# A change to a kernel

A Trainium2 kernel in Tile. Each change is traced through the code before it is run; then its result is given, and at the end why.

## The inputs

From the reference program:

~~~python
D_MODEL = 1024
BATCH = 1
SEQ = 512
DEPTH = 2
D_FF = 4 * D_MODEL
EPS = 1e-6
NEG_BIG = -1e30
M_HEADS = 4
M_DIM = D_MODEL // 16
M_WIDTH = M_HEADS * M_DIM
M_CONV = 4
M_CHUNK = 128
A_HEADS = 4
A_DIM = D_MODEL // 16
A_WIDTH = A_HEADS * 2 * A_DIM
ROT_DIM = A_DIM // 4
ROPE_THETA = 500000.0
Q_BLOCK = 128
H_HEADS = 4
H_DK = D_MODEL // 16
H_DV = D_MODEL // 16
H_WIDTH = H_HEADS * H_DV
H_CHUNK = 64
D_MIX = M_WIDTH + A_WIDTH + H_WIDTH
M_COLS = 4 * M_WIDTH + 2 * M_HEADS
A_COLS = 3 * A_WIDTH
H_COLS = 4 * H_WIDTH
D_IN = M_COLS + A_COLS + H_COLS
N_A_LAYERS = DEPTH // 2
N_B_LAYERS = DEPTH - N_A_LAYERS
D_FF_2 = ((8 * D_MODEL // 3 + 255) // 256) * 256
N_FFN_PER_LAYER = 2
POOL_WINDOWS = (2, 4, 8, 16)
POOL_GROUPS = len(POOL_WINDOWS)
POOL_GROUP_DIM = D_MODEL // POOL_GROUPS
ATTN_GROUPS = ((128, 1), (512, 4), (2048, 16))
N_ATTN_GROUPS = len(ATTN_GROUPS)
HEAD_DIM = 64
HEADS_PER_GROUP = D_MODEL // (2 * HEAD_DIM)
O_WIDTH = HEADS_PER_GROUP * HEAD_DIM
def setup_inputs(seed=0):
    out = dict(first_inputs(seed))
    for name, value in second_inputs(seed + 1).items():
        if name != "x":
            out[name + "_2"] = value
    return out
def setup_inputs(seed=0):
    import zlib
    import numpy as np
    out = dict(_drawn_inputs(seed))
    spreads = {}
    factors = {'mlstm_norm_g': 22.603,
     'diff_q_norm_g': 4.649,
     'diff_k_norm_g': 4.394,
     'diff_subln_g': 4.06,
     'hgrn_lb_param': 2.904,
     'hgrn_norm_g': 24.03,
     'kv_norm_gain_2': 61.357,
     'norm2_g': 2.84,
     'pool_scale_2': 23.56,
     'norm_gain_2': 4.376}
    for name, (base, spread) in spreads.items():
        noise = np.random.default_rng([zlib.crc32(name.encode()), seed]).standard_normal(out[name].shape)
        drawn = base * np.exp(spread * noise) if base else spread * noise
        out[name] = __import__('jax').numpy.asarray(drawn.astype(out[name].dtype))
    for name, factor in factors.items():
        out[name] = (out[name] * factor).astype(out[name].dtype)
    return out
~~~

## The kernel

This version passes the check below. Parts that the changes do not touch are left out, as marked.

~~~python
import math
from contextlib import ExitStack, contextmanager
import concourse.bass as bass
import concourse.tile as tile
from concourse import mybir
F32 = mybir.dt.float32
F32R = mybir.dt.float32r
I32 = mybir.dt.int32
U8 = mybir.dt.uint8
AF = mybir.ActivationFunctionType
OP = mybir.AluOpType
AX = mybir.AxisListType
PSUM = bass.MemoryType.PSUM
T = 512
D = 1024
KD = D // 128
KP = 4
EPS = 1e-6
NEG = -1e30
MAGIC = 1.5 * 2.0 ** 23
NATURAL = [slice(c * 128, (c + 1) * 128) for c in range(4)]
BYCLASS = [slice(r, T, 4) for r in range(4)]
FULL = slice(0, T)
HALVES = [slice(0, T // 2), slice(T // 2, T)]
LEVELS = [64, 32, 16, 8, 4, 2, 1]
# ... lines 26 to 32 stand in the diff
        self.h, self.l, self.t0 = h, l, t0
    def at(self, k, tok):
        s = slice(tok.start - self.t0, tok.stop - self.t0, tok.step)
        return self.h[:, k, s], self.l[:, k, s]
class Norm:
    def __init__(self, r, R):
        self.r, self.R, self.acc, self.last = r, R, {}, {}
def go(stream):
# ... lines 41 to 45 left out
class Side:
    def __init__(self, stream):
        self.stream, self.done, self.value = stream, False, None
    def run(self):
        self.value = yield from self.stream
        self.done = True
    def join(self):
        while not self.done:
            yield 0.5
        return self.value
def weave(stream):
    live = [[0.0, stream]]
    while live:
# ... lines 59 to 64 left out
        if isinstance(y, Side):
            live.append([e[0], y.run()])
        else:
            e[0] += y
class Kern:
    def __init__(self, ctx, tc, d):
        self.tc, self.nc, self.d = tc, tc.nc, d
        p = lambda name, **kw: ctx.enter_context(tc.tile_pool(name=name, **kw))
        self.const = p("const", bufs=1)
        self.big = p("big", bufs=SLABS)
        self.wpool = p("wpool", bufs=1)
        self.tmp = p("tmp", bufs=1)
        self.mm = p("mm", bufs=3, space=PSUM)
        self.ax = p("ax", bufs=2, space=PSUM)
        self.hx = p("hx", bufs=2, space=PSUM)
        self.hold = p("hold", bufs=1, space=PSUM)
        self.dram = p("dram", bufs=1, space=bass.MemoryType.DRAM)
    @contextmanager
    def phase(self, name):
        with self.tc.tile_pool(name=name, bufs=1) as p:
            outer, self.ph = getattr(self, "ph", None), p
            yield p
            self.ph = outer
    def tt(self, tag, n=T, dt=F32):
        return self.tmp.tile([128, T], dt, name=tag, tag=tag, bufs=TMP[tag])[:, :n]
    def small(self, tag, shape, bufs=2):
        return self.tmp.tile(list(shape), F32, name=tag, tag=tag, bufs=bufs)
    def slab(self, name, dt=F32):
        return self.big.tile([128, 8 * T], dt, name=name, tag="slab", bufs=SLABS)
    def acts(self, name):
        return self.slab(name).rearrange("p (k t) -> p k t", k=8)
    def pair(self, name):
        return Pair(*(self.slab(name + x, F32R).rearrange("p (k t) -> p k t", k=8) for x in "hl"))
    def half_pair(self, name, tok):
        v = self.slab(name, F32R).rearrange("p (x k t) -> p x k t", x=2, k=8)
        return Pair(v[:, 0], v[:, 1], tok.start)
    def ps(self):
        return self.mm.tile([128, 512], F32, name="ps_mm", tag="mm")
# ... lines 103 to 106 left out
    def aux(self):
        return self.ax.tile([128, 512], F32, name="ps_ax", tag="ax")
    def setup(self):
# ... lines 110 to 112 left out
        ji = self.tt("t_up", 128, I32)
# ... lines 114 to 141 left out
    def g2(self, l, n):
        o = (l * 6 + n) * KD
        return self.colA[:, o:o + KD]
    def colb(self, which, l=0):
        o = {"norm1": 0, "norm2": 16, "kv": 32, "pool": 40, "conv": 48, "lb": 80}[which]
        n = {"norm1": 8, "norm2": 8, "kv": 8, "pool": 8, "conv": 16, "lb": 2}[which]
        return self.colB[:, o + l * n:o + (l + 1) * n]
    def piece(self, w, rows, c0, n=256):
# ... lines 150 to 170 left out
    def gemm_f(self, w, c0, X, ks=range(8), r0=0, n=256, tok=FULL):
        nc = self.nc
        nt = tok.stop - tok.start
        nm = n // 128
        banks = [self.ps() for _ in range(nm * nt // T or 1)]
        outs = [banks[m * nt // T][:, m * nt % T:m * nt % T + nt] for m in range(nm)]
        share = nt < T
        i = 0
        for seg in self.segments(ks):
            W = self.piece(w, [r0 + k for k in seg], c0, n)
            for m, ps in enumerate(outs):
                for a, k in enumerate(seg):
                    wh, wl = (x[:, a, m * 128:m * 128 + 128] for x in (W.h, W.l))
                    xh, xl = X.at(k, tok)
                    first = i + a == 0 and not (share and m)
                    last = i + a == len(ks) - 1 and not (share and m < nm - 1)
                    nc.tensor.matmul(ps, wh, xh, start=first, stop=False)
                    nc.tensor.matmul(ps, wh, xl, start=False, stop=False)
                    nc.tensor.matmul(ps, wl, xh, start=False, stop=last)
                yield len(seg) * 3 * nt / 2400
            i += len(seg)
        return list(enumerate(outs))
    def gemm_t(self, w, c0, X, toks, n=256):
        nc = self.nc
        banks = [self.ps() for _ in range(len(toks) // 2)]
        outs = [banks[c // 2][:, (c % 2) * n:(c % 2) * n + n] for c in range(len(toks))]
        for seg in self.segments(range(KD)):
            W = self.piece(w, seg, c0, n)
            for c, (ps, tok) in enumerate(zip(outs, toks)):
                for a, k in enumerate(seg):
                    xh, xl = X.at(k, tok)
                    wh, wl = W.h[:, a, :n], W.l[:, a, :n]
                    nc.tensor.matmul(ps, xh, wh, start=c % 2 == 0 and k == 0, stop=False)
                    nc.tensor.matmul(ps, xl, wh, start=False, stop=False)
                    nc.tensor.matmul(ps, xh, wl, start=False, stop=c % 2 == 1 and k == KD - 1)
                yield len(seg) * 3 * n / 2400
        return list(enumerate(outs))
    def split(self, X, k, src, tok=FULL, g=None):
        nc = self.nc
        h, l = X.at(k, tok)
        if g is None:
            nc.scalar.activation(h, src, AF.Copy)
            nc.vector.tensor_tensor(l, src, h.bitcast(F32), op=OP.subtract)
        else:
            nc.scalar.activation(h, src, AF.Copy, scale=g)
            nc.vector.scalar_tensor_tensor(l, src, g, h.bitcast(F32), op0=OP.mult, op1=OP.subtract)
    def norm(self, name):
        return Norm(self.small("r4_" + name, (128, 4)), self.tt("R"))
    def square(self, st, k, src, tok):
        nc = self.nc
        n, t0 = tok.stop - tok.start, tok.start
        sq = self.tt("sq_acc" if k == 0 else "sq", n)
        nc.scalar.activation(sq, src, AF.Square)
        if k == 0:
            st.acc[t0] = sq
        elif k == KD - 1:
            st.last[t0] = sq
        else:
            nc.gpsimd.tensor_tensor(st.acc[t0], st.acc[t0], sq, op=OP.add)
    def rstd(self, st, tok, out, by=None, times=None):
        nc = self.nc
        ps = self.aux()
# ... lines 233 to 240 left out
        r, ps = out[:, sl], ps[:, sl]
        if by is None:
            nc.vector.tensor_scalar(v, ps, 1.0 / D, EPS, op0=OP.mult, op1=OP.add)
        else:
            nc.vector.tensor_tensor(v, ps, by[:, sl], op=OP.mult)
            nc.vector.tensor_tensor(v, v, by[:, sl], op=OP.mult)
            nc.vector.tensor_scalar(v, v, 1.0 / D, EPS, op0=OP.mult, op1=OP.add)
# ... lines 248 to 252 left out
    def spread(self, r, R, tok):
        nc = self.nc
        ps = self.aux()
        for c in range(tok.start // 128, tok.stop // 128):
            nc.tensor.matmul(ps[:, NATURAL[c]], r[:, c:c + 1].to_broadcast([128, 128]), self.ident,
                             start=True, stop=True)
        nc.scalar.activation(R[:, tok], ps[:, tok], AF.Copy)
    def feed(self, X, nm, k, gains, tok):
        src = self.h[:, k, tok]
        self.split(X, k, src, tok, gains[:, k:k + 1])
        self.square(nm, k, src, tok)
    def finish(self, nm, tok):
        self.rstd(nm, tok, nm.r)
        self.spread(nm.r, nm.R, tok)
    def load_x(self, x, nxt):
        nc = self.nc
        self.h = self.acts("h")
        raws = []
        for c in range(4):
            raw = self.wpool.tile([128, KP, 256], F32, name="w_raw", bufs=WB[0]).rearrange("p a b -> p (a b)")
            for a in range(2):
                (nc.sync, nc.scalar)[a].dma_start(raw[:, a * 512:a * 512 + 512], x[c * 128:(c + 1) * 128, a * 512:a * 512 + 512])
            raws.append(raw)
        self.setup()
        X, nm = self.pair("X"), self.norm("pre")
        for x, tok in enumerate(HALVES):
            for kk in range(0, KD, 2):
                ps = self.aux()
# ... lines 281 to 287 left out
            self.finish(nm, tok)
        return X, nm
    def store_x(self, out, tok):
        nc = self.nc
        for c in range(tok.start // 128, tok.stop // 128):
            ov = self.slab("out")
            for half in range(2):
                ps = self.aux()
                for j in range(4):
                    nc.tensor.transpose(ps[:, NATURAL[j]], self.h[:, half * 4 + j, NATURAL[c]], self.ident)
                (nc.vector.tensor_copy(ov[:, :512], ps) if half == 0 else nc.scalar.activation(ov[:, 512:1024], ps, AF.Copy))
                nc.sync.dma_start(out[c * 128:(c + 1) * 128, half * 512:half * 512 + 512], ov[:, half * 512:half * 512 + 512])
    def down(self, w, j0, n, hid, consume, first=False, last=False, tok=FULL):
        for mp in range(KD // 2):
            for m, ps in (yield from self.gemm_f(w, mp * 256, hid, range(n), j0, tok=tok)):
                consume(first, last, mp * 2 + m, ps, tok)
    def relu2_ffn(self, start, proj, w_up, w_down, gains):
        nc = self.nc
        nxt = {}
        def up(j0, hid, s, tok):
            for m, ps in (yield from self.gemm_f(w_up, j0 * 128, X, tok=tok)):
                n = tok.stop - tok.start
                t, a = self.tt("t_up", n), self.tt("t_act", n)
                nc.vector.scalar_tensor_tensor(t, ps, 0.0, R[:, tok], op0=OP.max, op1=OP.mult)
                nc.scalar.activation(a, t, AF.Square)
                self.split(hid, s + m, a, tok)
        def consume(first, last, m, ps, tok):
            hm = self.h[:, m, tok]
            nc.vector.tensor_tensor(hm, hm, ps, op=OP.add)
            if last:
                self.feed(*nxt["X"], m, gains, tok)
        def part(tok):
# ... lines 320 to 322 left out
            yield from self.down(w_down, 0, 8, hid, consume, tok=tok)
        chunks = [(j, 8) for j in range(0, 32, 8)]
        yield from start()
        X, nm = yield from proj(HALVES[0])
        R = nm.R
# ... lines 328 to 331 left out
        for j, n in chunks[1:]:
            hid = self.pair("hid")
            for s in range(0, n, 2):
                yield from up(j + s, hid, s, FULL)
            if prev:
                yield from self.down(w_down, *prev, consume)
            prev = (j, n, hid)
        nxt["X"] = (self.pair("X"), self.norm("pre"))
# ... lines 340 to 346 stand in the diff
        def up(j0, hid, s, tok):
            n = tok.stop - tok.start
            ts = []
            for m, pg in (yield from self.gemm_f(w_gate, j0 * 128, X, tok=tok)):
                t = self.tt("t_up", n)
                nc.vector.tensor_tensor(t, pg, R[:, tok], op=OP.mult)
                nc.scalar.activation(t, t, AF.Silu)
                ts.append(t)
            for m, pu in (yield from self.gemm_f(w_up, j0 * 128, X, tok=tok)):
                a = self.tt("t_act", n)
                nc.vector.tensor_tensor(a, ts[m], pu, op=OP.mult)
                self.split(hid, s + m, a, tok)
        def consume(first, last, m, ps, tok):
            fm = f[0][:, m, tok]
            if first:
                nc.scalar.activation(fm, ps, AF.Copy)
            else:
                nc.vector.tensor_tensor(fm, fm, ps, op=OP.add)
            if last:
                self.square(pn, m, fm, tok)
        chunks = [(0, 8), (8, 8), (16, 6)]
        prev = None
        for j, n in chunks:
            hid = self.pair("hid")
            steps = [(s, FULL) for s in range(0, n, 2)]
            if j == 0:
# ... lines 373 to 378 stand in the diff
                yield from self.down(w_down, *prev, consume, first=prev[0] == 0)
            prev = (j, n, hid)
        pn = self.norm("post")
        for tok in HALVES:
            yield from self.down(w_down, *prev, consume, last=True, tok=tok)
            self.postnorm(f[0], pn, gain, tok, by=nm.r, times=0.5)
            after(tok)
    def postnorm(self, f, pn, gain, tok, by=None, times=None):
        nc = self.nc
# ... lines 388 to 396 stand in the diff
        def after(tok):
            if not got:
                got["X"], got["n"] = self.pair("X"), self.norm("pre")
            for k in range(KD):
                self.feed(got["X"], got["n"], k, gains, tok)
            if finish:
                self.finish(got["n"], tok)
        return (lambda: got["X"]), (lambda: got["n"]), after
    def out_proj(self, Y, w, gain, after, ks):
        nc = self.nc
        f, pn = self.acts("f"), self.norm("post")
        for tok in HALVES:
            for mp in range(KD // 2):
                for m, ps in (yield from self.gemm_f(w, mp * 256, Y, ks, tok=tok)):
                    fm = f[:, mp * 2 + m, tok]
                    nc.scalar.activation(fm, ps, AF.Copy)
                    self.square(pn, mp * 2 + m, fm, tok)
            self.postnorm(f, pn, gain, tok)
            after(tok)
    def first_consts(self):
        nc, c = self.nc, self.ph
        z = self.tt("t_up")
# ... lines 419 to 435 left out
        for hs in LEVELS:
# ... lines 437 to 447 left out
            nc.vector.tensor_tensor(blk[:, 0:1], blk[:, 0:1], blk[:, 1:2], op=OP.add)
            tf = self.tt("t_act")
# ... lines 450 to 456 left out
    def layer_consts(self, l):
        nc, c, d = self.nc, self.ph, self.d
        def row(name, ap, n):
            t = c.tile([128, n], F32, name="row_" + name) if name else self.tt("t_act", n)
            nc.gpsimd.dma_start(t, ap.to_broadcast([128, n]))
# ... lines 462 to 476 left out
        pr = self.tt("t_up", 128).rearrange("p (a d) -> p a d", a=2)
# ... lines 478 to 480 left out
        nc.vector.tensor_reduce(sm, pr, axis=AX.X, op=OP.add)
        nc.scalar.activation(sm, sm, AF.Exp)
        nc.vector.tensor_tensor(self.lam, sm[:, 0:1], sm[:, 1:2], op=OP.subtract)
        nc.vector.tensor_scalar(self.lam, self.lam, init, None, op0=OP.add)
        if l:
            p0, p1 = self.colb("lb", 0), self.colb("lb", 1)
# ... lines 487 to 500 left out
    def first_mixers(self, l, X, nm, gains):
        nc, d = self.nc, self.d
        self.layer_consts(l)
        W, Wo = d["w_in"][l], d["w_out"][l]
# ... lines 505 to 512 left out
        qk = self.slab("s_qk").rearrange("p (x k t) -> p x k t", x=2, k=4)
        order = [6, 7, 0, 1, 2, 3, 4, 5]
        got = []
        def heads(hds, tok):
            for hd in hds:
                yield from self.diff_head(hd, tok, qk[:, 0], qk[:, 1], v, mix[:, :, 256:768])
        yield from self.hgrn(l, W, X, nm, s1)
        H = Side(self.hgrn_heads(s1, s4, mix[:, :, 768:1024]))
        yield H
        am, em = yield from self.mlstm(l, W, X, nm, s2, mq)
        M = Side(self.mlstm_heads(am, em, s2, mq, mix[:, :, 0:256]))
        yield M
        sides = [H, M]
        for mp in range(2):
# ... lines 527 to 538 left out
        def proj(tok):
# ... lines 540 to 543 left out
            Y = self.half_pair("Y", tok)
# ... lines 545 to 589 left out
        for t, c0 in zip(og, (3336, 768)):
# ... lines 591 to 599 left out
    def mlstm(self, l, W, X, nm, s2, qk):
        nc, ph = self.nc, self.ph
        r, R = nm.r, nm.R
        cw = self.colb("conv", l)
        v1 = s2[:, 1024:2064].rearrange("p (c h d) -> p c h d", c=4, d=65)
        M = s2[:4, 3088:3600]
        gt = self.tt("sq")
        for _, ps in (yield from self.gemm_f(W, [(1024, 32, 0), (1028, 32, 32), (1060, 64, 64)], X, n=128)):
# ... lines 608 to 614 left out
        nc.scalar.activation(e, e, AF.Exp, scale=-1.0)
# ... lines 616 to 620 left out
        nc.vector.tensor_tensor_scan(M, one, a, 0.0, op0=OP.mult, op1=OP.max)
        nc.vector.tensor_tensor(b, b, M, op=OP.add)
# ... lines 623 to 631 left out
        for mp in range(2):
            for m, ps in (yield from self.gemm_f(W, mp * 256, X)):
                kt = mp * 2 + m
# ... lines 635 to 646 left out
        for c, ps in (yield from self.gemm_t(W, 512, X, NATURAL)):
            nc.scalar.activation(v1[:, c, :, 0:64], ps.rearrange("p (h d) -> p h d", d=64), AF.Copy,
                                 scale=r[:, c:c + 1])
        return am, em
    def mlstm_heads(self, am, em, s2, qk, mix):
        nc = self.nc
        v1 = s2[:, 1024:2064].rearrange("p (c h d) -> p c h d", c=4, d=65)
        M = s2[:4, 3088:3600]
        for hd in range(4):
# ... lines 656 to 678 left out
            den = self.small("m_den", (128, 4))
# ... lines 680 to 685 left out
    def hgrn(self, l, W, X, nm, s1):
        nc, ph = self.nc, self.ph
        r, R = nm.r, nm.R
        q, k, B = (s1[:, i * 1024:i * 1024 + 1024].rearrange("p (m t) -> p m t", m=2) for i in range(3))
        v = s1[:, 3072:].rearrange("p (c x) -> p c x", c=4)
        for tok in HALVES:
# ... lines 692 to 694 left out
        for m, ps in (yield from self.gemm_f(W, 2824, X)):
# ... lines 696 to 729 left out
        for c, ps in (yield from self.gemm_t(W, 3080, X, NATURAL)):
            nc.scalar.activation(v[:, c], ps, AF.Copy, scale=r[:, c:c + 1])
    def hgrn_heads(self, s1, s4, mix):
        nc, ph = self.nc, self.ph
# ... lines 734 to 746 left out
        for m in range(2):
            qm, km, Bm, A = qs[:, m], ks[:, m], Bs[:, m], As[:, m]
            qk = self.tt("hE")
# ... lines 750 to 824 left out
    def diff_qkv(self, mp, W, X, nm, qk, v, room):
        nc = self.nc
        r = nm.r
        for x, c0, g in ((0, 1032, self.q_g), (1, 1544, self.k_g)):
            y = room[:, :, mp * 256:mp * 256 + 256]
            for c, ps in (yield from self.gemm_t(W, c0 + mp * 256, X, NATURAL)):
                nc.scalar.activation(y[:, c], ps, AF.Copy, scale=r[:, c:c + 1])
            ss = self.squares64(y)
            rr = self.small("rr16", (128, 16))
            self.mean_rstd(rr, ss, 64)
            for c in range(4):
                yc = y[:, c].rearrange("p (h d) -> p h d", d=64)
                nc.vector.tensor_tensor(yc, yc, rr[:, c * 4:c * 4 + 4, None].to_broadcast([128, 4, 64]), op=OP.mult)
                nc.gpsimd.tensor_tensor(yc, yc, g[:, None, :].to_broadcast([128, 4, 64]), op=OP.mult)
            y4 = y.rearrange("p c (h d) -> p c h d", d=64)
            y1, y2 = y4[:, :, :, 0:8], y4[:, :, :, 8:16]
            tb = self.tt("t_act").rearrange("p (i c h d) -> p i c h d", i=4, c=4, h=4)
            cb = self.rcos[:, :, None, :].to_broadcast([128, 4, 4, 8])
            sb = self.rsin[:, :, None, :].to_broadcast([128, 4, 4, 8])
# ... lines 844 to 846 left out
            nc.vector.tensor_tensor(y2, tb[:, 2], tb[:, 3], op=OP.add)
            for b in range(2):
                ps = self.aux()
                for c in range(4):
                    nc.tensor.transpose(ps[:, NATURAL[c]], y[:, c, b * 128:b * 128 + 128], self.ident)
                nc.scalar.activation(qk[:, x, mp * 2 + b], ps, AF.Copy)
        for c, ps in (yield from self.gemm_t(W, 2056 + mp * 256, X, NATURAL)):
            nc.scalar.activation(v[:, c, mp * 256:mp * 256 + 256], ps, AF.Copy, scale=r[:, c:c + 1])
    def diff_head(self, hd, tok, qT, kT, v, mix):
# ... lines 856 to 858 left out
        for i in range(i0, i0 + 2):
            n = (i + 1) * 128
            p = [self.ph.tile([128, T], F32, name=f"a_p{x}", bufs=2) for x in range(2)]
            st = self.small("a_st", (128, 2, 2))
            for x in range(2):
                hp = slice(x * 64, x * 64 + 64)
                ps = (self.aux, self.aux2)[x]()
                nc.tensor.matmul(ps[:, :n], qT[hp, hd, NATURAL[i]], kT[hp, hd, :n], start=True, stop=True)
                dg = ps[:, n - 128:n]
                nc.vector.tensor_tensor(dg, dg, self.m_own, op=OP.add)
                nc.vector.tensor_reduce(st[:, x, 0:1], ps[:, :n], axis=AX.X, op=OP.max)
                nc.vector.tensor_scalar(st[:, x, 0:1], st[:, x, 0:1], -1.0, None, op0=OP.mult)
                nc.scalar.activation(p[x][:, :n], ps[:, :n], AF.Exp, bias=st[:, x, 0:1], accum_out=st[:, x, 1:2])
            dn = self.small("a_dn", (128, 2))
# ... lines 873 to 876 left out
            pt = self.aux()
            for j in range(i + 1):
                nc.tensor.transpose(pt[:, NATURAL[j]], p[0][:, NATURAL[j]], self.ident)
            at = self.ph.tile([128, T], F32, name="a_t", bufs=2)
            nc.scalar.activation(at[:, :n], pt[:, :n], AF.Copy)
            for j in range(i + 1):
                nc.tensor.matmul(po[:, NATURAL[i - i0]], at[:, NATURAL[j]], v[:, j, hd * 128:hd * 128 + 128],
                                 start=j == 0, stop=j == i)
            yield COST["D"][i0 > 0]
        sq = self.ph.tile([128, T], F32, name="a_t", bufs=2)[:, :256]
        s2 = self.small("a_s2", (128, 2))
        r2 = self.small("a_r2", (128, 2))
        nc.scalar.activation(sq, po[:, :256], AF.Square)
        nc.vector.tensor_reduce(s2, sq.rearrange("p (c d) -> p c d", c=2), axis=AX.X, op=OP.add)
        self.mean_rstd(r2, s2, 128)
        for c in range(2):
            nc.vector.scalar_tensor_tensor(mix[:, i0 + c, hd * 128:hd * 128 + 128], po[:, NATURAL[c]], r2[:, c:c + 1],
                                           self.s_g, op0=OP.mult, op1=OP.mult)
    def rope_tables(self, c, positions, inv_freq):
        nc = self.nc
        pi = self.tt("t_up", dt=I32)
        nc.gpsimd.dma_start(pi, positions.to_broadcast([128, T]))
        inv = c.tile([128, 2], F32, name="inv_freq")
        nc.gpsimd.dma_start(inv, inv_freq)
        ang = self.tt("t_act")
        nc.vector.tensor_copy(ang, pi)
        nc.vector.tensor_scalar(ang, ang, inv[:, 0:1], None, op0=OP.mult)
        for unit, bits, parts in ((2 * math.pi * 4096, 7, 6), (2 * math.pi, 11, 4)):
            k = self.tt("sq")
            nc.vector.tensor_scalar(k, ang, 1.0 / unit, MAGIC, op0=OP.mult, op1=OP.add)
            nc.vector.tensor_scalar(k, k, MAGIC, None, op0=OP.subtract)
            rest = unit
            for _ in range(parts):
# ... lines 910 to 912 left out
                nc.vector.scalar_tensor_tensor(ang, k, -part, ang, op0=OP.mult, op1=OP.add)
        nc.vector.tensor_scalar(ang, ang, math.pi, -math.pi, op0=OP.min, op1=OP.max)
        ab = self.tt("sq")
        nc.vector.tensor_scalar(ab, ang, -1.0, None, op0=OP.mult)
        nc.vector.tensor_tensor(ab, ab, ang, op=OP.max)
        halfpi = c.tile([128, 1], F32, name="halfpi")
        nc.vector.memset(halfpi, math.pi / 2)
        self.cos = c.tile([128, T], F32, name="cos_t")
        self.sin = c.tile([128, T], F32, name="sin_t")
# ... lines 922 to 969 stand in the diff
        jm = self.tt("t_up", 128)
        self.m_own, self.m_prev, self.m_16 = (ph.tile([128, 128], F32, name="m_" + n) for n in ("own", "prev", "cls"))
        nc.vector.memset(jm, 0.0)
        for m, pat, cm in ((self.m_own, [[-1, 128]], 1), (self.m_prev, [[1, 128]], -1)):
            nc.gpsimd.affine_select(m, jm, pattern=pat, base=0, channel_multiplier=cm, compare_op=OP.is_ge, fill=NEG)
        nc.vector.memset(self.m_16, NEG)
        v = self.m_16.rearrange("p (a b) -> p a b", b=4)
        mod = self.small("mod4", (128, 4))
        sel = self.small("sel4", (128, 32))
        nc.vector.tensor_reduce(mod, self.ident.rearrange("p (a b) -> p b a", b=4), axis=AX.X, op=OP.max)
        ow = self.m_own.rearrange("p (a b) -> p a b", b=4)
# ... lines 981 to 1014 stand in the diff
        for half in range(2):
            ps = self.aux2()
            s = self.tt("t_up")
            p = self.tt("t_act")
            neg = self.small("neg2", (128, 2), 4)
            cols = []
            n = 0
            for i in (2 * half, 2 * half + 1):
                s0 = i - 1 if g == 0 and i else i
                w = (i + 1 - s0) * 128
                cols.append((i, s0, n, w))
                nc.tensor.matmul(ps[:, n:n + w], qt[hp, hd // 2, NATURAL[i]], kt[hp, hd // 2, s0 * 128:s0 * 128 + w],
                                 start=True, stop=True)
                f = rq[:, i:i + 1]
                own = self.m_16 if g == 2 else self.m_own
                if w == 256:
                    nc.vector.scalar_tensor_tensor(s[:, n:n + 128], ps[:, n:n + 128], f, self.m_prev, op0=OP.mult, op1=OP.add)
                o = n + w - 128
# ... lines 1033 to 1043 stand in the diff
            pt = self.tt("sq")
            nc.scalar.activation(pt[:, :n], pt_ps[:, :n], AF.Copy)
            for i, s0, o, w in cols:
                nb = w // 128
# ... lines 1048 to 1054 stand in the diff
    def reorder(self, src, out, n, back):
        nc = self.nc
        frm, to = (NATURAL, BYCLASS) if back else (BYCLASS, NATURAL)
        ps = self.aux()
        for c in range(4):
            nc.tensor.transpose(ps[:n, NATURAL[c]], src[:, c], self.ident)
        rows = self.tt("t_up")[:n]
        if back:
            nc.vector.tensor_copy(rows, ps[:n])
        else:
            nc.vector.tensor_copy(rows.rearrange("p (j r) -> p r j", r=4), ps[:n].rearrange("p (r j) -> p r j", r=4))
        pt = self.aux()
# ... lines 1067 to 1084 stand in the diff
            nc.vector.tensor_tensor(F[:, :, g], nat[:, :, g, 0], M, op=OP.subtract)
        nc.scalar.activation(F, F, AF.Exp)
        for g in range(3):
            if g == 0:
                nc.vector.tensor_tensor(den, F[:, :, g], nat[:, :, g, 1], op=OP.mult)
            else:
                nc.vector.tensor_tensor(t, F[:, :, g], nat[:, :, g, 1], op=OP.mult)
                nc.vector.tensor_tensor(den, den, t, op=OP.add)
# ... lines 1093 to 1114 stand in the diff
        P = self.pair("P")
        rc = self.small("rc", (128, 16))
        nc.gpsimd.iota(rc, pattern=[[1, 16]], base=1, channel_multiplier=0, allow_small_or_imprecise_dtypes=True)
# ... lines 1118 to 1126 stand in the diff
            w = 2 << g
            for m, u in enumerate(us[g]):
                s = u
                for j in range(g + 1):
                    n = 1 << j
                    s2 = self.ph.tile([128, T], F32, name="p_s", bufs=3)
                    nc.vector.tensor_copy(s2[:, :n], s[:, :n])
                    nc.vector.tensor_tensor(s2[:, n:], s[:, n:], s[:, :T - n], op=OP.add)
                    s = s2
                e = self.small("p_e", (128, 16))
                nc.vector.tensor_tensor(e[:, :w], s[:, :w], rc[:, :w], op=OP.mult)
                nc.vector.scalar_tensor_tensor(s[:, w:], s[:, w:], 1.0 / w, u[:, w:], op0=OP.mult, op1=OP.subtract)
                nc.vector.tensor_tensor(s[:, :w], e[:, :w], u[:, :w], op=OP.subtract)
                self.split(P, g * 2 + m, s)
        def mix(g):
            for m, ps in (yield from self.gemm_f(w_group.rearrange("g c d -> (g c) d"), 0, P, range(g * 2, g * 2 + 2))):
                k = g * 2 + m
                self.split(Y, k, ps, FULL, scale[:, k:k + 1])
        for tok in HALVES:
# ... lines 1146 to 1149 left out
        yield from enter(1, FULL)
        pool(1)
        yield from mix(3)
        yield from enter(0, FULL)
# ... lines 1154 to 1156 left out
        return Y
    def run(self, out):
        weave(self.steps(out))
    def steps(self, out):
        d = self.d
        out = out.rearrange("b t d -> (b t) d")
        X, nm = self.load_x(d["x"].rearrange("b t d -> (b t) d"), lambda: self.colb("norm1", 0))
        with self.phase("first"):
            self.first_consts()
            for l in range(2):
                halves = yield from self.first_mixers(l, X, nm, self.colb("norm2", l))
                X, nm = yield from self.relu2_ffn(*halves, d["w_up"][l], d["w_down"][l],
                                       self.colb("norm1", 1) if l == 0 else self.g2(0, 0))
        with self.phase("rope") as rope:
            self.rope_tables(rope, d["positions_2"], d["inv_freq"])
# ... lines 1172 to 1183 stand in the diff
                if l == 0:
# ... lines 1185 to 1190 stand in the diff
_INS = [
    "x", "norm1_g", "w_in", "mlstm_conv_w", "mlstm_gate_b", "mlstm_norm_g", "diff_q_norm_g", "diff_k_norm_g",
    "diff_lambda", "diff_subln_g", "hgrn_lb_param", "hgrn_norm_g", "w_out", "norm2_g", "w_up", "w_down",
    "positions_2", "norm_gain_2", "ffn_w_gate_2", "ffn_w_up_2", "ffn_w_down_2", "pool_w_in_2", "pool_w_group_2",
    "pool_scale_2", "pool_w_out_2", "kv_norm_gain_2", "w_k_2", "w_v_2", "attn_w_q_2", "attn_w_o_2",
]
def _tables():
    import numpy as np
# ... lines 1199 to 1204 left out
    ang = np.arange(T, dtype=f)[:, None] * inv8[None, :]
    return {"inv_freq": inv_freq, "rope_cos": np.cos(ang).astype(f), "rope_sin": np.sin(ang).astype(f)}
def kernel(**inputs):
# ... lines 1208 to 1216 left out
    out = nc.dram_tensor("out_0", (1, T, D), F32, kind="ExternalOutput").ap()
    with tile.TileContext(nc, schedule_with_timeline_sim=True) as tc, ExitStack() as ctx:
        Kern(ctx, tc, d).run(out)
    r = run_bass_kernel_spmd(nc, [arrays], core_ids=[0])
    return r.results[0]["out_0"]
~~~

## The check

Each version is built for the chip and then run in the instruction-level simulator with its race detector on. The run must end, and the outputs must be finite and agree with the reference within bounds. A version can fail by a data race, a semaphore race, a deadlock, NaN or inf, wrong values, a read of memory that it has not written, or a refusal by the build. The simulator fills memory that was never written with NaN and refuses most reads of bytes that still belong to an earlier tile. Tile gives a tile its slot at its first write; tiles of one tag take their slots in the order in which the code first writes them, while other ready work may be reordered; a deadlock over slots is found when the kernel is built.

## Change 1, to the kernel above

~~~diff
--- before.py
+++ after.py
@@ -26,7 +26,7 @@
 SLABS = 8
 WB = (3, 2, 2)
 EARLY = (0, 2)
-COST = {"H": 4.5, "M": 3.0, "D": (4.0, 7.0)}
+COST = {"T": 4.0, "H": 4.5, "M": 3.0, "D": (4.0, 7.0)}
 TMP = {"t_up": 3, "t_act": 2, "sq": 2, "sq_acc": 2, "R": 2, "hE": 3}
 class Pair:
     def __init__(self, h, l, t0=0):
@@ -340,7 +340,7 @@
         yield from self.down(w_down, *prev, consume, last=True)
         self.finish(nxt["X"][1], FULL)
         return nxt["X"]
-    def swiglu_ffn(self, X, nm, w_gate, w_up, w_down, gain, after):
+    def swiglu_ffn(self, X, nm, w_gate, w_up, w_down, gain, after, beside=None):
         nc = self.nc
         R = nm.R
         f = [None]
@@ -373,6 +373,8 @@
                 steps = [(s, tok) for tok in HALVES for s in EARLY] + [x for x in steps if x[0] not in EARLY]
             for s, tok in steps:
                 yield from up(j + s, hid, s, tok)
+            if j == chunks[-1][0] and beside:
+                beside()
             if prev:
                 if f[0] is None:
                     f[0] = self.acts("f")
@@ -388,9 +390,9 @@
         self.rstd(pn, tok, pn.r, by=by, times=times)
         self.spread(pn.r, pn.R, tok)
         for k in range(KD):
-            t = self.tt("t_up", tok.stop - tok.start)
+            t = f[:, k, tok]
             hk = self.h[:, k, tok]
-            nc.vector.scalar_tensor_tensor(t, f[:, k, tok], gain[:, k:k + 1], pn.R[:, tok], op0=OP.mult, op1=OP.mult)
+            nc.vector.scalar_tensor_tensor(t, t, gain[:, k:k + 1], pn.R[:, tok], op0=OP.mult, op1=OP.mult)
             nc.vector.tensor_tensor(hk, hk, t, op=OP.add)
     def deferred(self, gains, finish=True):
         got = {}
@@ -922,48 +924,44 @@
         nc.scalar.activation(self.cos, ab, AF.Sin, bias=halfpi, scale=-1.0)
         nc.scalar.activation(self.sin, ang, AF.Sin)
         nc.vector.tensor_scalar(self.sin, self.sin, inv[:, 1:2], None, op0=OP.mult)
-    def qk_proj(self, W, X, cos, sin, g, dst):
-        nc = self.nc
-        for mp in range(2):
-            for m, ps in (yield from self.gemm_f(W, g * 512 + mp * 256, X)):
-                xs = self.tt("t_up")
-                t = self.tt("t_act")
-                for q in range(4):
-                    o = q ^ 1
-                    nc.scalar.activation(xs[32 * q:32 * q + 32], ps[32 * o:32 * o + 32], AF.Copy)
-                nc.vector.tensor_tensor(t, ps, cos, op=OP.mult)
-                nc.vector.tensor_tensor(xs, xs, sin, op=OP.mult)
-                out = dst[:, mp * 2 + m]
-                if g:
-                    out = out.rearrange("p (r j) -> p j r", r=4)
-                    t, xs = (a.rearrange("p (j r) -> p j r", r=4) for a in (t, xs))
-                nc.vector.tensor_tensor(out, t, xs, op=OP.add)
-    def v_proj(self, W, X, rn, rc, g, dst):
-        nc = self.nc
-        for mp in range(2):
-            for c, ps in (yield from self.gemm_t(W, g * 512 + mp * 256, X, BYCLASS if g else NATURAL)):
-                r = (rc if g else rn)[:, c:c + 1]
-                nc.scalar.activation(dst[:, c, mp * 256:mp * 256 + 256], ps, AF.Copy, scale=r)
+    def qk_proj(self, W, X, cos, sin, c0, dst, g):
+        nc = self.nc
+        for m, ps in (yield from self.gemm_f(W, c0, X)):
+            xs = self.tt("t_up")
+            t = self.tt("t_act")
+            for q in range(4):
+                o = q ^ 1
+                nc.scalar.activation(xs[32 * q:32 * q + 32], ps[32 * o:32 * o + 32], AF.Copy)
+            nc.vector.tensor_tensor(t, ps, cos, op=OP.mult)
+            nc.vector.tensor_tensor(xs, xs, sin, op=OP.mult)
+            out = dst[:, m]
+            if g:
+                out = out.rearrange("p (r j) -> p j r", r=4)
+                t, xs = (a.rearrange("p (j r) -> p j r", r=4) for a in (t, xs))
+            nc.vector.tensor_tensor(out, t, xs, op=OP.add)
+    def v_proj(self, W, X, r, c0, dst, g):
+        for c, ps in (yield from self.gemm_t(W, c0, X, BYCLASS if g else NATURAL)):
+            self.nc.scalar.activation(dst[:, c], ps, AF.Copy, scale=r[:, c:c + 1])
     def spill(self, name):
         t = self.dram.tile([128, KD, T], F32, name=name)
         self.nc.gpsimd.dma_start(t, self.h)
         return t
+    def kv_norm(self, ph, nm):
+        nc = self.nc
+        self.k_r = [ph.tile([128, 4], F32, name=f"k_r{x}") for x in range(2)]
+        nc.vector.tensor_copy(self.k_r[0], nm.r)
+        self.by_class(nm.r, self.k_r[1])
+        self.k_cos = ph.tile([128, T], F32, name="k_cos")
+        self.k_sin = ph.tile([128, T], F32, name="k_sin")
+        nc.vector.tensor_tensor(self.k_cos, self.cos, nm.R, op=OP.mult)
+        nc.vector.tensor_tensor(self.k_sin, self.sin, nm.R, op=OP.mult)
     def kv_source(self, h_kv, gains):
-        nc = self.nc
-        hk = self.acts("h_back")
-        nc.gpsimd.dma_start(hk, h_kv)
-        X, nm = self.pair("X"), self.norm("pre")
+        X = self.pair("X")
         for k in range(KD):
-            self.split(X, k, hk[:, k], FULL, gains[:, k:k + 1])
-            self.square(nm, k, hk[:, k], FULL)
-        self.finish(nm, FULL)
-        rc = self.small("r4_cls", (128, 4))
-        self.by_class(nm.r, rc)
-        cos = self.ph.tile([128, T], F32, name="cos_k")
-        sin = self.ph.tile([128, T], F32, name="sin_k")
-        nc.vector.tensor_tensor(cos, self.cos, nm.R, op=OP.mult)
-        nc.vector.tensor_tensor(sin, self.sin, nm.R, op=OP.mult)
-        return X, nm.r, rc, cos, sin
+            t = self.tt("t_up")
+            self.nc.gpsimd.dma_start(t, h_kv[:, k])
+            self.split(X, k, t, FULL, gains[:, k:k + 1])
+        return X
     def attn_consts(self):
         nc = self.nc
         ph = self.ph
@@ -981,34 +979,51 @@
         for b in range(4):
             nc.vector.tensor_scalar(sel, mod[:, b:b + 1].to_broadcast([128, 32]), -1.0, -NEG, op0=OP.add, op1=OP.mult)
             nc.vector.tensor_tensor(v[:, :, b], ow[:, :, b], sel, op=OP.min)
-    def dilated_mixer(self, h_kv, X, nm, kv_gains, w_q, w_k, w_v):
+    def dilated_mixer(self, Xk, X, nm, w_q, w_k, w_v):
         nc, ph = self.nc, self.ph
         self.attn_consts()
-        Xk, rn, rc, kcos, ksin = self.kv_source(h_kv, kv_gains)
         rq = [self.small(f"rq{i}", (128, 4)) for i in range(2)]
-        nc.vector.tensor_scalar(rq[0], nm.r, 0.125, None, op0=OP.mult)
-        self.by_class(rq[0], rq[1])
         saved = self.spill("h_mid")
-        vo = [self.slab("s_vo"), None]
         md = [ph.tile([128, 4, 2, 8], F32, name=f"att_md{g}") for g in range(3)]
-        O = []
-        for g in range(3):
-            qk = self.slab("s_qk").rearrange("p (x k t) -> p x k t", x=2, k=4)
-            if g == 2:
-                vo[1] = self.slab("s_vo")
-            v = vo[g // 2][:, (g % 2) * 2048:(g % 2) * 2048 + 2048].rearrange("p (c x) -> p c x", c=4)
-            yield from self.qk_proj(w_k, Xk, kcos, ksin, g, qk[:, 1])
-            yield from self.v_proj(w_v, Xk, rn, rc, g, v)
-            yield from self.qk_proj(w_q, X, self.cos, self.sin, g, qk[:, 0])
-            for hd in range(8):
-                yield from self.attn_head(g, hd, qk[:, 0], qk[:, 1], v, md[g], rq[g > 0])
-            O.append(v)
-        Y = self.pair("Y")
-        self.attn_join(O, md, Y)
+        Y = self.slab("Y", F32R).rearrange("p (x k t) -> p x k t", x=2, k=4)
+        Y = Pair(Y[:, 0], Y[:, 1])
+        last = None
+        for mp in range(2):
+            vo = [self.slab("s_vo"), None]
+            O, sides = [], []
+            for g in range(3):
+                if (3 * mp + g) % 2 == 0:
+                    s_qk = self.slab("s_qk")
+                o = (3 * mp + g) % 2 * 2048
+                qk = s_qk[:, o:o + 2048].rearrange("p (x k t) -> p x k t", x=2, k=2)
+                v = vo[0][:, g * 1024:g * 1024 + 1024].rearrange("p (c x) -> p c x", c=4)
+                c0 = g * 512 + mp * 256
+                yield from self.qk_proj(w_k, Xk, self.k_cos, self.k_sin, c0, qk[:, 1], g)
+                yield from self.v_proj(w_v, Xk, self.k_r[g > 0], c0, v, g)
+                if not (mp or g):
+                    nc.vector.tensor_scalar(rq[0], nm.r, 0.125, None, op0=OP.mult)
+                    self.by_class(rq[0], rq[1])
+                yield from self.qk_proj(w_q, X, self.cos, self.sin, c0, qk[:, 0], g)
+                O.append(v)
+                def heads(g, qk, v):
+                    for hd in range(4):
+                        yield from self.attn_head(g, hd, qk[:, 0], qk[:, 1], v, md[g], mp * 4 + hd, rq[g > 0])
+                sides.append(Side(heads(g, qk, v)))
+                yield sides[-1]
+            def join(sides, mp, O):
+                for side in sides:
+                    yield from side.join()
+                self.attn_join(mp, O, md, Y)
+            last = Side(join(sides, mp, O))
+            if mp == 0:
+                yield last
+                first = last
+        yield from first.join()
+        yield from last.run()
         self.h = self.acts("h")
         nc.gpsimd.dma_start(self.h, saved)
         return Y
-    def attn_head(self, g, hd, qt, kt, v, md, rq):
+    def attn_head(self, g, hd, qt, kt, v, md, col, rq):
         nc = self.nc
         hp = slice((hd % 2) * 64, (hd % 2) * 64 + 64)
         po = self.held()
@@ -1033,11 +1048,11 @@
                 nc.vector.scalar_tensor_tensor(s[:, o:o + 128], ps[:, o:o + 128], f, own, op0=OP.mult, op1=OP.add)
                 n += w
             for a, (i, s0, o, w) in enumerate(cols):
-                m = md[:, i, 0, hd:hd + 1]
+                m = md[:, i, 0, col:col + 1]
                 nc.vector.tensor_reduce(m, s[:, o:o + w], axis=AX.X, op=OP.max)
                 nc.vector.tensor_scalar(neg[:, a:a + 1], m, -1.0, None, op0=OP.mult)
                 nc.scalar.activation(p[:, o:o + w], s[:, o:o + w], AF.Exp, bias=neg[:, a:a + 1],
-                                     accum_out=md[:, i, 1, hd:hd + 1])
+                                     accum_out=md[:, i, 1, col:col + 1])
             pt_ps = self.aux()
             for o in range(0, n, 128):
                 nc.tensor.transpose(pt_ps[:, o:o + 128], p[:, o:o + 128], self.ident)
@@ -1048,7 +1063,7 @@
                 for b in range(nb):
                     nc.tensor.matmul(po[:, i * 64:i * 64 + 64], pt[:, o + b * 128:o + b * 128 + 128],
                                      v[:, s0 + b, hd * 64:hd * 64 + 64], start=b == 0, stop=b == nb - 1)
-            yield 2.0
+            yield COST["T"]
         nc.vector.tensor_copy(v[:, :, hd * 64:hd * 64 + 64], po[:, :256].rearrange("p (i d) -> p i d", i=4))
     def by_class(self, r, out):
         self.reorder(r[:, :, None], out[:, :, None], 1, True)
@@ -1067,18 +1082,17 @@
         for c in range(4):
             nc.tensor.transpose(pt[:, c * n:c * n + n], rows[:, to[c]], self.ident[:n, :n])
         nc.vector.tensor_copy(out, pt[:, :4 * n].rearrange("p (c x) -> p c x", c=4))
-    def attn_join(self, O, md, Y):
+    def attn_join(self, mp, O, md, Y):
         nc, ph = self.nc, self.ph
-        both = ph.tile([128, 4, 2, 16], F32, name="both")
+        md = [m[:, :, :, mp * 4:mp * 4 + 4] for m in md]
+        new = lambda name, *s: ph.tile([128, *s], F32, name="att_" + name, bufs=2)
+        both = new("both", 4, 2, 2, 4)
         for g in (1, 2):
-            nc.vector.tensor_copy(both[:, :, g - 1], md[g].rearrange("p c a h -> p c (a h)"))
-        nat = ph.tile([128, 4, 3, 2, 8], F32, name="nat")
+            nc.vector.tensor_copy(both[:, :, g - 1], md[g])
+        nat = new("nat", 4, 3, 2, 4)
         nc.vector.tensor_copy(nat[:, :, 0], md[0])
-        self.reorder(both.rearrange("p c g x -> p c (g x)"), nat[:, :, 1:].rearrange("p i g a h -> p i (g a h)"), 32, False)
-        M = ph.tile([128, 4, 8], F32, name="att_M")
-        F = ph.tile([128, 4, 3, 8], F32, name="att_F")
-        den = ph.tile([128, 4, 8], F32, name="att_den")
-        t = ph.tile([128, 4, 8], F32, name="att_t")
+        self.reorder(both.rearrange("p c g a h -> p c (g a h)"), nat[:, :, 1:].rearrange("p i g a h -> p i (g a h)"), 16, False)
+        M, F, den, t = new("M", 4, 4), new("F", 4, 3, 4), new("den", 4, 4), new("t", 4, 4)
         nc.vector.tensor_tensor(M, nat[:, :, 0, 0], nat[:, :, 1, 0], op=OP.max)
         nc.vector.tensor_tensor(M, M, nat[:, :, 2, 0], op=OP.max)
         for g in range(3):
@@ -1093,22 +1107,22 @@
         nc.vector.reciprocal(den, den)
         for g in range(3):
             nc.vector.tensor_tensor(F[:, :, g], F[:, :, g], den, op=OP.mult)
-        Fc = ph.tile([128, 4, 2, 8], F32, name="att_Fc")
-        self.reorder(F[:, :, 1:].rearrange("p c g h -> p c (g h)"), Fc.rearrange("p c g h -> p c (g h)"), 16, True)
+        Fc = new("Fc", 4, 2, 4)
+        self.reorder(F[:, :, 1:].rearrange("p c g h -> p c (g h)"), Fc.rearrange("p c g h -> p c (g h)"), 8, True)
         v = lambda a, c: a[:, c].rearrange("p (h d) -> p h d", d=64)
         for c in range(4):
             for g in range(3):
                 f = F[:, c, 0] if g == 0 else Fc[:, c, g - 1]
-                nc.vector.tensor_tensor(v(O[g], c), v(O[g], c), f[:, :, None].to_broadcast([128, 8, 64]), op=OP.mult)
+                nc.vector.tensor_tensor(v(O[g], c), v(O[g], c), f[:, :, None].to_broadcast([128, 4, 64]), op=OP.mult)
             nc.vector.tensor_tensor(O[1][:, c], O[1][:, c], O[2][:, c], op=OP.add)
-        for k in range(4):
-            ps = self.ps()
+        for k in range(2):
+            ps = self.aux()
             ks = slice(k * 128, k * 128 + 128)
             for i in range(4):
                 nc.tensor.matmul(ps[:, NATURAL[i]], O[0][:, i, ks], self.ident, start=i == 0, stop=False)
             for r in range(4):
                 nc.tensor.matmul(ps[:, BYCLASS[r]], O[1][:, r, ks], self.ident, start=False, stop=r == 3)
-            self.split(Y, k, ps)
+            self.split(Y, mp * 2 + k, ps)
     def pool_mixer(self, X, nm, w_in, w_group, scale):
         nc = self.nc
         R = nm.R
@@ -1118,9 +1132,10 @@
         nc.vector.reciprocal(rc, rc)
         Y = self.pair("Y")
         us = {}
+        ub = self.acts("s_u")
         def enter(g, tok):
             if g not in us:
-                us[g] = [self.ph.tile([128, T], F32, name="p_u", bufs=4) for _ in range(2)]
+                us[g] = [ub[:, g * 2 + m] for m in range(2)]
             for m, ps in (yield from self.gemm_f(w_in, g * 256, X, tok=tok)):
                 nc.vector.tensor_tensor(us[g][m][:, tok], ps, R[:, tok], op=OP.mult)
         def pool(g):
@@ -1172,12 +1187,14 @@
             for l in range(2):
                 ffn = lambda i: (d["ffn_w_gate_2"][l, i], d["ffn_w_up_2"][l, i], d["ffn_w_down_2"][l, i])
                 X2, n2, after = self.deferred(self.g2(l, 2))
-                yield from self.swiglu_ffn(X, nm, *ffn(0), self.g2(l, 1), after)
+                Xk = []
+                yield from self.swiglu_ffn(X, nm, *ffn(0), self.g2(l, 1), after,
+                                           (lambda: Xk.append(self.kv_source(h_kv, self.colb("kv")))) if l else None)
                 with self.phase("mixer"):
                     if l == 0:
                         Y = yield from self.pool_mixer(X2(), n2(), d["pool_w_in_2"][0], d["pool_w_group_2"][0], self.colb("pool"))
                     else:
-                        Y = yield from self.dilated_mixer(h_kv, X2(), n2(), self.colb("kv"), d["attn_w_q_2"][0], d["w_k_2"], d["w_v_2"])
+                        Y = yield from self.dilated_mixer(Xk[0], X2(), n2(), d["attn_w_q_2"][0], d["w_k_2"], d["w_v_2"])
                     X4, n4, after = self.deferred(self.g2(l, 4))
                     yield from self.out_proj(Y, (d["pool_w_out_2"] if l == 0 else d["attn_w_o_2"])[0], self.g2(l, 3), after,
                                   [6, 7, 4, 5, 2, 3, 0, 1] if l == 0 else range(4))
@@ -1185,6 +1202,7 @@
                     X6, n6, after = self.deferred(self.g2(1, 0))
                     yield from self.swiglu_ffn(X4(), n4(), *ffn(1), self.g2(l, 5), after)
                     X, nm = X6(), n6()
+                    self.kv_norm(rope, nm)
                     h_kv = self.spill("h_kv")
                 else:
                     yield from self.swiglu_ffn(X4(), n4(), *ffn(1), self.g2(l, 5), lambda tok: self.store_x(out, tok))
~~~

### Trace

1. Hunks in order.
 - `COST` gains "T": 4.0.
 - `swiglu_ffn` gains `beside`, called in the last chunk after the ups.
 - `postnorm` scales `f` in place instead of using a `t_up` tile.
 - `qk_proj` and `v_proj` handle one 256-column piece per call.
 - `kv_norm` is new and puts `k_r0`, `k_r1`, `k_cos`, `k_sin` in the rope pool.
 - `kv_source` loads by k through `t_up` and writes an X pair (two slabs).
 - `dilated_mixer` loops mp 0..1 and g 0..2, runs heads as `Side` streams, and makes Y one slab.
 - `attn_head` takes `col` into `md`.
 - `attn_join` works per mp on four heads, uses `aux` banks, and has `bufs=2` tiles.
 - `pool_mixer` puts `us` in slab `s_u`.
 - `steps` passes `Xk` and calls `kv_norm`.

2. `postnorm`: `t = f[:, k, tok]`, then `scalar_tensor_tensor(t, t, gain, pn.R...)`. Is an element read after being overwritten? Source and destination are exactly the same elements, and each (k, tok) is scaled once. `square` read f earlier, and that dependence is tracked on the tile. No later reader wants unscaled f: the second half's `down` adds into its own `tok` only. Closed.

3. Slab slots at `beside()`, 8 in all. Live in the last chunk are h (1), X (2), hid of j=8 (2), hid of j=16 (2) and f (1), which is 8. `kv_source` needs two more. X's last readers are the `up` calls issued before `beside()`, so X's two release without needing anything later. Then `down` of the j=8 chunk frees its hid pair, and `deferred` takes that pair for X2: h, f, Xk 2, hid 2, X2 2 = 8. No cycle.

4. Slabs in `dilated_mixer`. After the spill, h frees. Xk 2, X2 2, `s_vo` 1, `s_qk` 1 = 6. At g=2, 3*0+2 = 2 is even, so there is a second `s_qk`: 7. At mp=1 the second `s_vo` makes 8. (3+0)%2 = 1 keeps the second `s_qk`'s upper half. At mp=1, g=1, the value 4 is even, so a third `s_qk` is wanted. The first one's readers, the mp=0 g=0 and g=1 heads, are over. Y, first written by the first join, adds one: Xk 2, X2 2, vo 2, qk 2, Y 1 = 8. It fits. The returning h waits on X, Xk and the rest, which need nothing from it.

5. Does `k_r`/`k_cos` get written before use? `self.kv_norm(rope, nm)` runs at the end of layer 0 and the mixer that reads them is in layer 1; the pool `rope` is still open. `Xk.append(...)` runs in the layer 1 swiglu before `Xk[0]`. Written first in both cases.

6. Partition and shape checks. `both` viewed as "p c (g a h)" has 2*2*4 = 16 columns, and `reorder(..., 16, False)` agrees. `Fc` has 2*4 = 8, and 8 is passed. `O[g]` chunk c has 256 columns, 4 heads of 64. `ks` runs over 2 blocks of 128. `Y` is k = mp*2 + k, 0..3, inside the 4 of `x=2, k=4`. `ub[:, g * 2 + m]` reaches 7 of 8. All inside.

7. The stream timing. Per g, main yields for k: 2 m × 8 k × 3×512/2400 = 10.24; for v: 4 × 8 × 3×256/2400 = 10.24; for q: 10.24; total 30.72. A heads side yields 4.0 twice per head, for 4 heads: 32. With t = 0 at the yield of the g=0 side, that side's heads begin at 0, 8, 16, 24. The g=1 side is added at 30.72 and its heads begin at 30.72, 38.72, 46.72, 54.72. The g=2 side is added at 61.44 and its heads begin at 61.44, 69.44, 77.44, 85.44. The choosing lines of `weave` are left out; the printed `e[0] += y` and `live.append([e[0], y.run()])` give each stream a clock, consistent with taking the least.

8. The `po = self.held()` overlap. The g=0 side's last copy out of `po` is issued at 32, after the g=1 side's first `po` write at 30.72. Is that a cycle? The copy needs only matmuls already issued, and nothing of the new `po`; other ready work may be reordered, so it can go first. `held`'s lines are left out, so its depth is unseen. Nothing printed makes a cycle here.

9. Which column does each head write? `heads(g, qk, v)` takes g, qk and v as parameters, but its body passes `mp * 4 + hd`. `mp` is not a parameter; it is the loop variable of the enclosing `dilated_mixer`, read each time the call is evaluated. `join(sides, mp, O)` does take mp as a parameter, so the two differ.

10. By hand for mp = 0. For g=0, heads begin up to t = 24, and main is still in mp = 0: cols 0..3. For g=1, heads begin up to 54.72, and main leaves g=2's projections at 61.44: cols 0..3. For g=2 the side is yielded at 61.44; main resumes, builds `join`, yields `last` at no cost, and enters mp = 1 before any further clock step. Head 0 may be evaluated with mp 0 or 1, depending on ties. Head 1 begins at 69.44, when main is in the mp = 1 k projection (61.44 to 71.68): col = 1*4+1 = 5. Heads 2 and 3 begin at 77.44 and 85.44, both before main ends mp=1's g=0 at 92.16: cols 6 and 7.

11. Who else writes `md[2][:, :, :, 1:4]`? Only `attn_head` writes md, through `tensor_reduce(m, ...)` and `accum_out=md[:, i, 1, col:col + 1]`. The mp = 1 heads write cols 4..7 as well. So columns 1, 2, 3 of `att_md2` have no writer at all; there is no memset.

12. The reader: `join` finishes the three sides at about 93.44 and calls `self.attn_join(mp, ...)` with mp = 0. There `md = [m[:, :, :, 0:4] ...]` and `nc.vector.tensor_copy(both[:, :, g - 1], md[g])` for g = 2 copies columns 0..3. Three of the four, in both the max and the sum rows, were never written in this tile; the bytes are fill or an older phase's data. This does not depend on engine order, because the instruction stream itself lacks the writes.

13. Remaining places: in `attn_join`, `split` reads an `aux` bank accumulated by one group with `start=i == 0` at the first matmul only. The first identity matmul clears the bank's written-bits, the others land on disjoint columns, and the BYCLASS ones add. Per the Trainium skill's PSUM page, writes without the first flag overwrite where the bit is clear and add where set, so the sums are right.

14. Weighing. Slots, shapes and new names hold on the printed lines. The late-read `mp` in `heads` is certain for heads 1 to 3 of the last group of mp = 0, and it leaves columns of `att_md2` unwritten that the first join copies. The expected first failure is that read of unwritten bytes; NaN or wrong values would only follow from it.

Verdict before the run: it reads memory that it has not written, or goes out of bounds (chance of passing: 4 in 100).

### Result

The version read memory that it had not written, or went out of bounds.

~~~text
RuntimeError: Attempt to read data for sbuf tensor att_md2_23350 (id: 2788) accessed memory that's potentially conflicting with
  - p_s_16599 (line 1147, 
~~~

## Trying a fix

Step 9 names the fault, steps 10 to 12 its consequence: `att_md2_23350` (id 2788) is group 2's `md`, whose columns 1 to 3 lack writers. `p_s_16599`, line 1147, is `pool_mixer`'s earlier tile; the message is cut there. `heads` must bind `mp` at creation, as `join` does.

~~~diff
--- before.py
+++ after.py
@@ -1006,8 +1006,8 @@
                 yield from self.qk_proj(w_q, X, self.cos, self.sin, c0, qk[:, 0], g)
                 O.append(v)
-                def heads(g, qk, v):
+                def heads(mp, g, qk, v):
                     for hd in range(4):
                         yield from self.attn_head(g, hd, qk[:, 0], qk[:, 1], v, md[g], mp * 4 + hd, rq[g > 0])
-                sides.append(Side(heads(g, qk, v)))
+                sides.append(Side(heads(mp, g, qk, v)))
                 yield sides[-1]
             def join(sides, mp, O):
~~~

Each generator keeps its own `mp`, so `col` is 0 to 3 for the first three sides and 4 to 7 for the last three. Every column that either join copies then has a writer. No tile, slot or yield is added. The remaining risk is a second fault behind the first, in overlapping `po` tiles or in values the stopped run never compared; the printed lines show none, so a pass is likely. Chance of passing: 88 in 100.

The patched version passed the check.

The run confirms that binding `mp` when the generator is made removes the fault and that no second one lay behind it in the check; the patched version was not run on a chip. The patch cures the fault, adds no order and gives up no part of the change. `join` already takes `mp` as a parameter, and the printed code shows no other place to mend.

## Why change 1 failed

A Python generator's body reads a free variable of the enclosing function when the line runs, not when the generator is made; a parameter is fixed at the call. Before the change, the head loop ran inside the loop over `g` through `yield from`, with `hd` itself as the column, so no head outlived its iteration.

By the code, a chip would be harmed too: the softmax join would take stale bytes as maxima and sums (not run).

The trace in hindsight. The verdict before the run was right. Steps 9 to 12 decided it.

Step 4 is false: "Xk 2, X2 2, vo 2, qk 2, Y 1 = 8" adds to 9, above the eight slabs, so "It fits" does not follow from that count. Y and the third `s_qk` cannot both take the first `s_qk`'s slot, so one must wait for another release; mp = 0's `s_vo`, free after the first join, can serve the third `s_qk`. The patched version keeps those slab lines and passed the check, which settles that doubt.

Steps 7 and 10 rest on the left-out choosing lines of `weave`, step 8 on the left-out `held`. The result leaves head 0's column in the failing version open.

To carry over. When a loop body defines a generator that runs on after its iteration, check every name read inside it that the loop rebinds: one not bound when the generator is made, as a parameter is, takes the value it has when the line runs, and here that sent writes to other columns than the reader takes.
